# A change to a kernel

A Trainium2 kernel in raw Bass for eight cores. Each change is traced through the code before it is run; then its result is given, and at the end why.

## The inputs

From the reference program:

~~~python
D_MODEL = 2048
BATCH = 8
SEQ = 2048
DEPTH = 1
DEC_BATCH = 16
DEC_SEQ = 32
PAST_LEN = 2048
CHUNK = 64
D_M = D_MODEL // 2
H_M = 4
DH_M = D_M // H_M
D_H = D_MODEL // 2
DH_H = 128
H_H = D_H // DH_H
CONV_W = 4
D_FF = 4 * D_MODEL
EPS = 1e-6
kernel_name = "hybrid_mlstm_hgrn2_streaming_step"
def setup_inputs(seed: int = 0) -> dict:
    key = jax.random.key(seed)
    ks = jax.random.split(key, 24)
    _, n_in = _split_points()
    nrm = jax.random.normal
    b_if = jnp.concatenate([
        0.1 * nrm(ks[7], (DEPTH, H_M)),
        jnp.broadcast_to(jnp.linspace(3.0, 6.0, H_M), (DEPTH, H_M)) + 0.1 * nrm(ks[8], (DEPTH, H_M)),
    ], axis=-1)
    return {
        "x_prompt": nrm(ks[0], (BATCH, SEQ, D_MODEL), jnp.float32),
        "x_sample": nrm(ks[1], (DEC_BATCH, DEC_SEQ, D_MODEL), jnp.float32),
        "cache_mlstm_conv": nrm(ks[2], (DEPTH, DEC_BATCH, CONV_W - 1, 2 * D_M), jnp.float32),
        "state_mlstm_C": 0.3 * nrm(ks[3], (DEPTH, DEC_BATCH, H_M, DH_M, DH_M), jnp.float32),
        "state_mlstm_n": 0.3 * nrm(ks[4], (DEPTH, DEC_BATCH, H_M, DH_M), jnp.float32),
        "state_mlstm_m": 0.5 * nrm(ks[5], (DEPTH, DEC_BATCH, H_M), jnp.float32),
        "state_hgrn_S": 0.3 * nrm(ks[6], (DEPTH, DEC_BATCH, H_H, DH_H, DH_H), jnp.float32),
        "g_mix": 1.0 + 0.02 * nrm(ks[9], (DEPTH, D_MODEL)),
        "w_in": nrm(ks[10], (DEPTH, D_MODEL, n_in)) * D_MODEL ** -0.5,
        "b_if": b_if,
        "w_conv": nrm(ks[11], (DEPTH, CONV_W, 2 * D_M)) * CONV_W ** -0.5,
        "b_conv": 0.02 * nrm(ks[12], (DEPTH, 2 * D_M)),
        "g_mnorm": 1.0 + 0.02 * nrm(ks[13], (DEPTH, H_M, DH_M)),
        "g_hnorm": 1.0 + 0.02 * nrm(ks[14], (DEPTH, D_H)),
        "hgrn_lb_logits": 0.5 * nrm(ks[15], (DEPTH + 1, D_H)),
        "w_branch_a": nrm(ks[16], (DEPTH, D_M, D_MODEL)) * D_M ** -0.5,
        "w_branch_b": nrm(ks[17], (DEPTH, D_H, D_MODEL)) * D_H ** -0.5,
        "w_out": nrm(ks[18], (DEPTH, D_MODEL, D_MODEL)) * D_MODEL ** -0.5,
        "g_ffn": 1.0 + 0.02 * nrm(ks[19], (DEPTH, D_MODEL)),
        "w_ff1": nrm(ks[20], (DEPTH, D_MODEL, D_FF)) * D_MODEL ** -0.5,
        "w_ff2": nrm(ks[21], (DEPTH, D_FF, D_MODEL)) * D_FF ** -0.5,
        "g_final": 1.0 + 0.02 * nrm(ks[22], (D_MODEL,)),
    }
~~~

## The kernel

This version passes the check below. Parts that the changes do not touch are left out, as marked.

~~~python
import numpy as np
from contextlib import ExitStack
import concourse.bass as bass
import concourse.mybir as mybir
from concourse.bass_utils import run_bass_kernel_spmd
F32 = mybir.dt.float32
BF16 = mybir.dt.bfloat16
AF = mybir.ActivationFunctionType
ALU = mybir.AluOpType
D = 2048
NCORE = 8
SEQ = 2048
EPS = 1e-6
C_QK, C_V, C_OM, C_IF, C_FH, C_IH, C_QH, C_GH, C_GA, C_GB = 0, 2048, 3072, 4096, 4104, 5128, 6152, 7176, 8200, 10248
NPART = 4
NHALF = 6
PAGE = 256
U_K, U_Q, U_V, U_QH, U_IH, U_FH, U_OM, U_GH, U_P3, U_OUT, U_FF = 0, 2, 4, 6, 8, 10, 12, 14, 16, 28, 32
CO_ID, CO_MNEG, CO_M01, CO_SEL, CO_BM = 0, 128, 256, 384, 896
CW = 900
PO_GMIX, PO_GFFN, PO_GHN, PO_GMN, PO_WCONV, PO_BCONV, PO_LBL, PO_BIF = 0, 16, 32, 40, 48, 112, 128, 144
PW = 146
class Res:
    __slots__ = ("name", "lw", "rd", "excl")
    def __init__(self, name, excl=False):
        self.name = name
        self.lw = None
        self.rd = {}
        self.excl = excl
class Sched:
    def __init__(self, nc, es):
        self.nc = nc
        self.es = es
        self.eng = {"pe": nc.tensor, "act": nc.scalar, "dve": nc.vector, "pool": nc.gpsimd, "sp": nc.sync}
        self.sem = {}
        self.cnt = {}
        for e in ("pe", "act", "dve"):
            self.sem[e] = es.enter_context(nc.semaphore("sem_" + e))
            self.cnt[e] = 0
        self.seen = {e: {} for e in self.eng}
        self.dsem = {}
        self.dcnt = {}
    def _wait(self, e, tok):
        key, sem, val = tok
        if self.seen[e].get(key, 0) >= val:
            return
        self.eng[e].wait_ge(sem, val)
        self.seen[e][key] = val
    def _deps(self, e, reads, writes):
        deps = {}
        def add(tok):
            if tok is None:
                return
            key = tok[0]
            if key == e and e == "pe":
                return
            if key not in deps or deps[key][2] < tok[2]:
                deps[key] = tok
# ... lines 59 to 66 left out
    def _commit(self, tok, reads, writes):
        for r in reads:
            r.rd[tok[0]] = tok
        for r in writes:
            r.lw = tok
            r.rd = {}
    def op(self, e, fn, reads=(), writes=()):
        writes = list(writes) + [r for r in reads if r.excl]
        reads = [r for r in reads if not r.excl]
        self._deps(e, reads, writes)
        ins = fn()
        self.cnt[e] += 1
        ins.then_inc(self.sem[e], 1)
        tok = (e, self.sem[e], self.cnt[e])
        self._commit(tok, reads, writes)
        return tok
    def dma(self, q, semname, out, in_, reads=(), writes=()):
        if semname not in self.dsem:
            self.dsem[semname] = self.es.enter_context(self.nc.semaphore("dq_" + semname))
            self.dcnt[semname] = 0
        key = "dma_" + semname
        if self.dcnt[semname]:
            self._wait(q, (key, self.dsem[semname], self.dcnt[semname]))
        self._deps(q, reads, writes)
        ins = self.eng[q].dma_start(out=out, in_=in_)
        self.dcnt[semname] += 16
        ins.then_inc(self.dsem[semname], 16)
        tok = (key, self.dsem[semname], self.dcnt[semname])
        self._commit(tok, reads, writes)
        return tok
    def finish(self):
        toks = [(e, self.sem[e], self.cnt[e]) for e in ("pe", "act", "dve") if self.cnt[e] > 0]
        toks += [("dma_" + n, s, self.dcnt[n]) for n, s in self.dsem.items() if self.dcnt[n] > 0]
        for e in ("pe", "act", "dve", "sp"):
            for t in toks:
                if t[0] != e:
                    self._wait(e, t)
class Buf:
    def __init__(self, name, tensor, nbytes):
        self.t = tensor
        self.nbytes = nbytes
        self.pages = [Res(f"{name}.{i}") for i in range((nbytes + PAGE - 1) // PAGE)]
    def v(self, off, dt, *shape):
        return View(self, off, dt, shape)
# ... lines 111 to 132 left out
    def __getitem__(self, k):
        return self.ap[k]
    def p(self, i=None, j=None):
        if i is None:
            lo, hi = self.off, self.off + self.nb
        else:
            lo = self.off + i * self.step
            hi = self.off + (i + 1 if j is None else j) * self.step
        return self.buf.pages[lo // PAGE:(hi + PAGE - 1) // PAGE]
def build_program():
    nc = bass.Bass("TRN2", target_bir_lowering=False)
    es = ExitStack()
    dt_in = lambda name, shape: nc.dram_tensor(name, list(shape), F32, kind="ExternalInput").ap()
    dt_out = lambda name, shape: nc.dram_tensor(name, list(shape), F32, kind="ExternalOutput").ap()
# ... lines 147 to 149 left out
    cC = dt_in("cC", (2, 128, 2048))
    cn = dt_in("cn", (2, 128, 8))
    cm = dt_in("cm", (4, 2))
    cS = dt_in("cS", (2, 128, 1024))
# ... lines 154 to 161 left out
    o_C_p = dt_out("o_C_p", (128, 2048))
    o_n_p = dt_out("o_n_p", (128, 8))
    o_m_p = dt_out("o_m_p", (4, 1))
    o_S_p = dt_out("o_S_p", (128, 1024))
    o_conv_s = dt_out("o_conv_s", (128, 96))
    o_C_s = dt_out("o_C_s", (2, 128, 2048))
    o_n_s = dt_out("o_n_s", (2, 128, 8))
    o_m_s = dt_out("o_m_s", (4, 2))
    o_S_s = dt_out("o_S_s", (2, 128, 1024))
    es.enter_context(nc.allow_non_contiguous_dma(reason="blocked scratch layouts"))
    def buf(name, nbytes):
        return Buf(name, es.enter_context(nc.sbuf_tensor(name, [128, nbytes // 4], F32)), nbytes)
    def sb(name, dt, *shape):
        n = 4 if dt == F32 else 2
        for s in shape:
            n *= s
        return buf(name, (n + 3) // 4 * 4).v(0, dt, *shape)
    wslot = [sb(f"wslot{i}", BF16, 8, 512) for i in range(NHALF)]
    b_xt, b_uh, b_ht, b_hg, b_aa = buf("xt", 32768), buf("uh", 16384), buf("ht", 16384), buf("hg", 16384), buf("aa", 16384)
    b_rr = buf("rr", 30720)
    Cm = sb("Cm", F32, 4, 2, 256)
    Cbf = sb("Cbf", BF16, 4, 2, 256)
    Sm = sb("Sm", F32, 8, 128)
    Sbf = sb("Sbf", BF16, 8, 128)
    nm = sb("nm", F32, 4, 2)
# ... lines 187 to 202 left out
    ones5 = sb("ones5", BF16, 2)
    ones_f = sb("ones_f", F32, 128)
    wif = sb("wif", BF16, 16, 8)
    lb_t, oml_t, noml_t = sb("lb_t", F32, 8), sb("oml_t", F32, 8), sb("noml_t", F32, 8)
# ... lines 207 to 211 left out
    Pt0 = sb("Pt0", BF16, 4, 128)
    gtm = sb("gtm", F32, 4, 16)
    decb = sb("decb", F32, 4, 4)
    sm = sb("sm", F32, 8, 4)
    den_sb = sb("den_sb", F32, 8)
    ssq4 = sb("ssq4", F32, 5, 4)
    aref = sb("aref", F32, 3, 4)
    psb = [es.enter_context(nc.psum_tensor(f"psb{i}", [128, 512], F32)) for i in range(8)]
    PB = [[Res(f"psbank{b}", excl=True)] for b in range(8)]
    def PSF(bank, off, n, parts=128):
        return psb[bank][0:parts, off:off + n]
    def PSB(bank, off, n, parts=128):
        return psb[bank][0:parts, :].bitcast(BF16)[:, off:off + n]
    S = Sched(nc, es)
    act_e, dve_e, pe_e = nc.scalar, nc.vector, nc.tensor
    dres = {}
    def DR(*key):
        if key not in dres:
            dres[key] = Res(str(key))
        return [dres[key]]
    def ACT(out, in_, func, reads, writes, **kw):
        return S.op("act", lambda: act_e.activation(out=out, in_=in_, func=func, **kw), reads, writes)
    def ACOPY(out, in_, reads, writes):
        return S.op("act", lambda: act_e.copy(out=out, in_=in_), reads, writes)
    def VCOPY(out, in_, reads, writes):
        return S.op("dve", lambda: dve_e.tensor_copy(out=out, in_=in_), reads, writes)
    def TT(out, in0, in1, op, reads, writes):
        return S.op("dve", lambda: dve_e.tensor_tensor(out=out, in0=in0, in1=in1, op=op), reads, writes)
    def TS(out, in0, s1, s2, op0, op1, reads, writes):
        if op1 is None:
            return S.op("dve", lambda: dve_e.tensor_scalar(out=out, in0=in0, scalar1=s1, scalar2=None, op0=op0), reads, writes)
        return S.op("dve", lambda: dve_e.tensor_scalar(out=out, in0=in0, scalar1=s1, scalar2=s2, op0=op0, op1=op1), reads, writes)
    def STT(out, in0, scalar, in1, op0, op1, reads, writes):
        return S.op("dve", lambda: dve_e.scalar_tensor_tensor(out=out, in0=in0, scalar=scalar, in1=in1, op0=op0, op1=op1), reads, writes)
    def SCAN(out, d0, d1, init, op0, op1, reads, writes):
        return S.op("dve", lambda: dve_e.tensor_tensor_scan(out=out, data0=d0, data1=d1, initial=init, op0=op0, op1=op1), reads, writes)
    def MEMSET(ap, val, writes):
        return S.op("dve", lambda: dve_e.memset(ap, val), (), writes)
    def MM(groups, reads, writes):
        def fn():
            ins = None
            for out, pairs in groups:
                n = len(pairs)
                for i, (l, r) in enumerate(pairs):
                    ins = pe_e.matmul(out, lhsT=l, rhs=r, start=(i == 0), stop=(i == n - 1))
            return ins
        return S.op("pe", fn, reads, writes)
    def TR(items, reads, writes):
        def fn():
            ins = None
            for out, in_, ident in items:
                ins = pe_e.transpose(out=out, in_=in_, identity=ident)
            return ins
        return S.op("pe", fn, reads, writes)
    tiles = [dict(kind="p", id=t, LB=128, NB=4, TT=512) for t in range(4)]
    TS_ = dict(kind="s", id=4, LB=32, NB=2, TT=64)
    for T in tiles + [TS_]:
        t, LB, NB, TT_ = T["id"], T["LB"], T["NB"], T["TT"]
        dr = lambda n, shape, dt: nc.dram_tensor(f"{n}{t}", list(shape), dt, kind="Internal").ap()
        T["kS"], T["qS"], T["qhS"] = (dr(n, (NB, 128, 8, LB), BF16) for n in ("kS", "qS", "qhS"))
        T["vS"], T["iS"] = (dr(n, (TT_, 1024), BF16) for n in ("vS", "iS"))
        T["fS"] = dr("fS", (NB, 128, 8, LB), F32)
        T["gS"] = dr("gS", (4, 2, TT_), F32)
        if T["kind"] == "p" and t > 0:
            T["hS"] = dr("hS", (128, 16, 512), BF16)
        p = T["kind"] == "p"
        T["hm"] = b_hg.v(0, BF16, 8, 512) if p else hgs.buf.v(0, BF16, 8, 64)
        T["oh"] = b_hg.v(8192, BF16, 8, 512) if p else hgs.buf.v(1024, BF16, 8, 64)
        T["hT"] = (b_ht.v(0, BF16, 16, 512), b_xt.v(16384, BF16, 16, 512), b_xt.v(0, BF16, 16, 512), b_ht.v(0, BF16, 16, 512), hTs)[t]
    P12U = [("V", 0), ("K", 0), ("V", 1), ("K", 1), ("QH", 0), ("Q", 0), ("QH", 1), ("Q", 1), ("IH", 0), ("IH", 1), ("FH", 0), ("FH", 1)]
    UB = {"K": U_K, "Q": U_Q, "V": U_V, "QH": U_QH, "IH": U_IH, "FH": U_FH}
    u12 = lambda lo, hi: [UB[k] + u for k, u in P12U[lo:hi]]
    u3, u4, uf = list(range(12, 28)), list(range(28, 32)), list(range(32, 64))
    fill = [(0, 4), (4, 8), (8, 12)]
    order = u12(0, 12) * 3
    for t in range(4):
        order += u3 + u4 + (u12(*fill[t]) if t < 3 else []) + uf
    ws = {"issued": 0, "next": 0}
    def ws_take(ids):
        i = ws["next"]
        assert order[i:i + len(ids)] == list(ids), (i, order[i:i + len(ids)], ids)
        while ws["issued"] < min(2 * len(order), 2 * i + NHALF):
            h = ws["issued"]
            s = h % NHALF
            if h == 2:
                S._deps("pool", ws["gate"], ())
            S.dma("pool", f"w{s}", wslot[s][:].rearrange("p a b -> p (a b)"), wu[order[h // 2], :, (h % 2) * 4096:(h % 2 + 1) * 4096],
                  (), wslot[s].p())
            ws["issued"] += 1
        ws["next"] += len(ids)
        out = []
        for m in range(len(ids)):
            lo, hi = wslot[(2 * (i + m)) % NHALF], wslot[(2 * (i + m) + 1) % NHALF]
            out.append((lambda kc, c0, c1, lo=lo, hi=hi: (lo if kc < 8 else hi)[:, kc % 8, c0:c1], lo.p() + hi.p()))
        return out
    lanes = {"a": [], "n": []}
    bg = {"acc": 0.0, "rate": 1.0, "last": "n"}
    def pull(only=None):
        names = [only] if only else (["n", "a"] if bg["last"] == "a" else ["a", "n"])
        for nm_ in names:
            q = lanes[nm_]
            while q:
                try:
                    next(q[0])
                    bg["last"] = nm_
                    return True
                except StopIteration:
                    q.pop(0)
        return False
    def tick():
        bg["acc"] += bg["rate"]
        while bg["acc"] >= 1.0:
            bg["acc"] -= 1.0
            if not pull():
                bg["acc"] = 0.0
    def drain(only=None):
        while pull(only):
            pass
    dbank = {"i": 0}
    def nbank():
        dbank["i"] = (dbank["i"] + 1) % 4
        return dbank["i"]
    xb = {"i": 0}
    def xbank():
        xb["i"] = (xb["i"] + 1) % 4
        return 4 + xb["i"]
    def dense_fm(wt, j, src, r_src, n, kcs=range(16), kw0=0):
        w, r_w = wt
        bank = nbank()
        MM([(PSF(bank, 0, n), [(w(kw0 + i, j * 128, (j + 1) * 128), src[:, kc, 0:n]) for i, kc in enumerate(kcs)])], r_w + r_src, PB[bank])
        return bank
    def tb_pages(v, k0, k1, t0, m):
        if v.step != 1024 or m != 128:
            return v.p(k0, k1)
        return [v.buf.pages[(v.off + kc * 1024 + t0 * 2) // PAGE] for kc in range(k0, k1)]
    def dense_tm(wt, src, t0, m):
        w, r_w = wt
        bank = nbank()
        MM([(PSF(bank, 0, 512, m), [(src[:, kc, t0:t0 + m], w(kc, 0, 512)) for kc in range(16)])], r_w + tb_pages(src, 0, 16, t0, m), PB[bank])
        return bank
    def norm_block(xap, r_x, LB, xn, sc, gcol, dst, t0):
        r_s = ssq.p()
        sq = ssq[0:LB, sc:sc + 1]
        ACT(xn[0:LB, :], xap, AF.Square, r_x, xn.p() + r_s, accum_out=sq)
        ACT(sq, sq, AF.Ln, r_s + eps_t.p(), r_s, scale=1.0 / D, bias=eps_t[0:LB, :])
        ACT(sq, sq, AF.Exp, r_s, r_s, scale=-0.5)
        TS(xn[0:LB, :], xap, sq, None, ALU.mult, None, r_x + r_s, xn.p())
        yield
        for half in range(2):
            bank = xbank()
            TR([(PSB(bank, c8 * 128, LB), xn[0:LB, (half * 8 + c8) * 128:(half * 8 + c8 + 1) * 128], ident_b[0:LB, 0:LB]) for c8 in range(8)],
               xn.p() + ident_b.p(), PB[bank])
            gb = par[:, gcol + half * 8:gcol + half * 8 + 8].unsqueeze(2).broadcast_to([128, 8, LB])
            TT(dst[:, half * 8:half * 8 + 8, t0:t0 + LB], PSB(bank, 0, 1024).rearrange("p (a c) -> p a c", a=8)[:, :, 0:LB], gb, ALU.mult,
               PB[bank] + par.p(), tb_pages(dst, half * 8, half * 8 + 8, t0, LB))
            if half == 0:
                yield
        yield
    def norm1(T, xviews, xnviews, blocks=None):
        LB = T["LB"] if T["kind"] == "p" else 64
        nb = 4 if T["kind"] == "p" else 1
        src = xp[T["id"] * 512:(T["id"] + 1) * 512, :] if T["kind"] == "p" else xs
        n = len(xviews)
        def load(b):
            xv = xviews[b % n]
            S.dma("sp", f"xl{b % n}", xv[0:LB, :], src[b * LB:(b + 1) * LB, :], (), xv.p())
        for b in range(min(n, nb)):
            load(b)
        yield
        yield
        for b in range(nb):
            xv = xviews[b % n]
            dst, t0 = (T["hT"], b * LB) if blocks is None else (blocks[b % 2], 0)
            yield from norm_block(xv[0:LB, :], xv.p(), LB, xnviews[b % len(xnviews)], b, PO_GMIX, dst, t0)
            if blocks is not None:
                S.dma("sp", f"hs{b % 2}", T["hS"][:, :, b * LB:(b + 1) * LB], dst[:], dst.p(), DR("H", T["id"], b))
            if b + n < nb:
                load(b + n)
                yield
        if T["kind"] == "p" and blocks is None and T["id"] > 0:
            S.dma("sp", "hs0", T["hS"].rearrange("p a b -> p (a b)"), T["hT"][:].rearrange("p a b -> p (a b)"), T["hT"].p(),
                  sum((DR("H", T["id"], b) for b in range(4)), []))
    def hload(t):
        T = tiles[t]
        T["hT"] = b_ht.v(0, BF16, 16, 512)
        S.dma("sp", "hld", T["hT"][:].rearrange("p a b -> p (a b)"), T["hS"].rearrange("p a b -> p (a b)"),
              sum((DR("H", t, b) for b in range(4)), []), T["hT"].p())
    def p12(ctxs, lo, hi, cvbuf, cvoff, nst, pre=None):
        stg = {"i": 0}
        cv = {"i": 0}
        for (kind, u) in P12U[lo:hi]:
            (wt,) = ws_take([UB[kind] + u])
            for T in ctxs:
                p = T["kind"] == "p"
                LB, NB, n, tid = T["LB"], T["NB"], T["TT"], T["id"]
                hT, r_hT = T["hT"], T["hT"].p()
                base = b_aa if p else hgs.buf
                stoff = (lambda k: k * 4096) if p else (lambda k: k * 1024)
                if kind in ("K", "Q", "QH"):
                    stg["i"] = (stg["i"] + 1) % nst
                    st = base.v(stoff(stg["i"]), BF16, NB, 4, LB)
                    late = []
                    for j in range(4):
                        bank = dense_fm(wt, j, hT, r_hT, n)
                        ps = PSF(bank, 0, n)
                        dst = st[:, :, j, :]
                        if kind == "QH":
                            ACOPY(dst, ps.rearrange("p (a b) -> p a b", a=NB), PB[bank], st.p())
                        else:
                            cv["i"] ^= 1
                            ns, sl = (1, 512) if p else (2, 32)
                            o = cvoff + cv["i"] * 4112
                            pad, acc = cvbuf.v(o, F32, ns, sl + 3), cvbuf.v(o + 2064, F32, ns, sl)
                            sg = cvbuf.v(cvoff + 8224, F32, ns, sl) if cv["i"] else rq.buf.v(0, F32, ns, sl)
                            hist = hist_p if p else hist_s
                            c16 = u * 4 + j + (0 if kind == "Q" else 8)
# ... lines 428 to 431 left out
                            VCOPY(tl[:, c16, :, :], pad[:, :, sl:sl + 3], pad.p(), tl.p(c16))
                            ACT(acc[:], pad[:, :, 3:3 + sl], AF.Identity, pad.p() + par.p(), acc.p(), scale=wc(3),
                                bias=par[:, PO_BCONV + c16:PO_BCONV + c16 + 1])
                            for ii in (2, 1, 0):
                                STT(acc[:], pad[:, :, ii:ii + sl], wc(ii), acc[:], ALU.mult, ALU.add, pad.p() + acc.p() + par.p(), acc.p())
                            def fin(acc=acc, sg=sg, dst=dst):
                                ACT(sg[:], acc[:], AF.Sigmoid, acc.p(), sg.p())
                                sp_ = lambda v: v[:].rearrange("p a b -> p (a b)").rearrange("p (a b) -> p a b", a=NB)
                                STT(dst, sp_(acc), 1.0 if kind == "Q" else 1.0 / 16.0, sp_(sg), ALU.mult, ALU.mult, acc.p() + sg.p(), st.p())
                            if late:
                                late.pop()()
                            late.append(fin)
                        if p:
# ... lines 445 to 447 left out
                    dd = T[{"K": "kS", "Q": "qS", "QH": "qhS"}[kind]]
                    S.dma("sp", f"st{'p' if p else 's'}{stg['i']}", dd[:, :, u * 4:u * 4 + 4, :].rearrange("b p c l -> p b (c l)"),
                          st[:].rearrange("p b c l -> p b (c l)"), st.p(), DR(kind, tid, u))
                elif kind in ("V", "IH"):
                    stg["i"] = (stg["i"] + 1) % nst
                    mb, m = (4, 128) if p else (1, 64)
                    st = base.v(stoff(stg["i"]), BF16, mb, 512)
                    for b in range(mb):
                        if pre is not None and (kind, u) == P12U[0]:
                            pre(b)
                        bank = dense_tm(wt, hT, b * m, m)
                        ACOPY(st[0:m, b, :], PSF(bank, 0, 512, m), PB[bank], st.p(b))
                        if p:
                            tick()
                    dd = T["vS" if kind == "V" else "iS"]
                    S.dma("sp", f"st{'p' if p else 's'}{stg['i']}", dd[:, u * 512:(u + 1) * 512].rearrange("(b p) n -> p b n", p=m),
                          st[0:m, :, :], st.p(), DR(kind, tid, u))
                else:
                    for jp in range(2):
                        stg["i"] = (stg["i"] + 1) % nst
                        st = base.v(stoff(stg["i"]), F32, NB, 2, LB)
                        for jj in range(2):
                            bank = dense_fm(wt, jp * 2 + jj, hT, r_hT, n)
                            ACT(st[:, :, jj, :], PSF(bank, 0, n).rearrange("p (a b) -> p a b", a=NB), AF.Sigmoid, PB[bank], st.p())
                            if p:
                                tick()
                        c0 = u * 4 + jp * 2
                        S.dma("sp", f"st{'p' if p else 's'}{stg['i']}", T["fS"][:, :, c0:c0 + 2, :].rearrange("b p c l -> p b (c l)"),
                              st[:].rearrange("p b c l -> p b (c l)"), st.p(), DR("FH", tid, u * 2 + jp))
            if (kind, u) == ("Q", 1):
                for T in ctxs:
                    p = T["kind"] == "p"
                    n, tid, hT = T["TT"], T["id"], T["hT"]
                    g = (b_aa.v(12288, F32, 2, 512) if p else rq.buf.v(0, F32, 2, 64))
                    for gi in range(2):
                        bank = nbank()
                        MM([(PSF(bank, 0, n, 4), [(wif[:, kc, gi * 4:gi * 4 + 4], hT[:, kc, 0:n]) for kc in range(16)])], wif.p() + hT.p(), PB[bank])
                        ACT(g[0:4, gi, :], PSF(bank, 0, n, 4), AF.Identity, PB[bank] + par.p(), g.p(), bias=par[0:4, PO_BIF + gi:PO_BIF + gi + 1])
                    S.dma("sp", f"gst{T['kind']}", T["gS"], g[0:4, :, :], g.p(), DR("G", tid))
                    if p:
                        T["rm_ready"]()
    R_KIN = 0
    rm_in = lambda b, LB: (b_rr.v((b % 2) * 8192, BF16, 8, LB), b_rr.v((b % 2) * 8192 + 2048, BF16, 8, LB), b_rr.v((b % 2) * 8192 + 4096, BF16, 1024))
    def rh_in(b, LB):
        o = ((b + (LB == 32)) % 2) * 8192
        return b_rr.v(o, BF16, 8, LB), b_rr.v(o + 2048, BF16, 1024), b_rr.v(o + 4096, F32, 8, LB)
    R_NEGM, R_T = 14336, 16384
    def rm_gates(T):
        LB, NB, n, tid = T["LB"], T["NB"], T["TT"], T["id"]
        p = T["kind"] == "p"
        row = lambda i, k=1: b_rr.v(R_T + i * 2048, F32, k, n)
        gv = b_rr.v(R_T, F32, 2, n)
        r1 = lambda i: b_rr.v(R_T + 4096 + i * 2048, F32, n)
        negM = b_rr.v(R_NEGM, F32, n)
        t1, F_, G_, M_, e1 = r1(0), r1(1), r1(2), r1(3), r1(4)
        rexp = b_rr.v(6144, F32, 4, 4)
        S.dma("sp", "gin", gv[0:4, :, :], T["gS"], DR("G", tid), gv.p())
        q = slice(0, 4)
        yield
        yield
        yield
        ACT(t1[q, :], gv[q, 1, :], AF.Abs, gv.p(), t1.p())
        ACT(t1[q, :], t1[q, :], AF.Exp, t1.p(), t1.p(), scale=-1.0)
        ACT(t1[q, :], t1[q, :], AF.Ln, t1.p() + ones_f.p(), t1.p(), bias=ones_f[q, 0:1])
        yield
        TS(F_[q, :], gv[q, 1, :], 0.0, None, ALU.min, None, gv.p(), F_.p())
        TT(t1[q, :], F_[q, :], t1[q, :], ALU.subtract, F_.p() + t1.p(), t1.p())
        yield
        if p:
            SCAN(F_[q, :], ones_f[q, 0:1].broadcast_to([4, n]), t1[q, :], 0.0, ALU.mult, ALU.add, ones_f.p() + t1.p(), F_.p())
        else:
            SCAN(F_[q, :], segs[q, 0:n], t1[q, :], 0.0, ALU.mult, ALU.add, segs.p() + t1.p(), F_.p())
# ... lines 520 to 522 left out
        else:
            for b in range(NB):
                cs = slice(b * LB, (b + 1) * LB)
                SCAN(M_[q, cs], G_[q, cs], G_[q, cs], m_ins[q, b:b + 1], ALU.max, ALU.max, G_.p() + m_ins.p(), M_.p())
        yield
        TS(negM[q, :], M_[q, :], -1.0, None, ALU.mult, None, M_.p(), negM.p())
        for b in range(NB):
            cs = slice(b * LB, (b + 1) * LB)
            if p:
# ... lines 532 to 559 left out
    def rm_load(T, b):
        LB, tid = T["LB"], T["id"]
        kin, qin, vin = rm_in(b, LB)
        S.dma("sp", f"kin{b % 2}", kin[:].rearrange("p c l -> p (c l)"), T["kS"][b].rearrange("p c l -> p (c l)"), DR("K", tid, 0) + DR("K", tid, 1), kin.p())
        S.dma("sp", f"qin{b % 2}", qin[:].rearrange("p c l -> p (c l)"), T["qS"][b].rearrange("p c l -> p (c l)"), DR("Q", tid, 0) + DR("Q", tid, 1), qin.p())
        S.dma("sp", f"vin{b % 2}", vin[0:LB, :], T["vS"][b * LB:(b + 1) * LB, :], DR("V", tid, 0) + DR("V", tid, 1), vin.p())
    def rm_block(T, b):
        LB, tid = T["LB"], T["id"]
        l = slice(0, LB)
# ... lines 569 to 642 left out
    def rh_load(T, b):
        LB, tid = T["LB"], T["id"]
        qh, iin, fin = rh_in(b, LB)
        S.dma("sp", f"qhin{b % 2}", qh[:].rearrange("p c l -> p (c l)"), T["qhS"][b].rearrange("p c l -> p (c l)"), DR("QH", tid, 0) + DR("QH", tid, 1), qh.p())
        S.dma("sp", f"iin{b % 2}", iin[0:LB, :], T["iS"][b * LB:(b + 1) * LB, :], DR("IH", tid, 0) + DR("IH", tid, 1), iin.p())
        S.dma("sp", f"fin{b % 2}", fin[:].rearrange("p c l -> p (c l)"), T["fS"][b].rearrange("p c l -> p (c l)"),
              sum((DR("FH", tid, i) for i in range(4)), []), fin.p())
    def rh_block(T, b):
        LB = T["LB"]
        l = slice(0, LB)
        MID = LB // 2 - 1
# ... lines 654 to 661 left out
        for u in range(2):
# ... lines 663 to 715 left out
            ACOPY(fu, o4, PB[6], r_f)
            for jj in range(4):
                j = j0 + jj
                STT(Sm[:, j, :], Sm[:, j, :], aref[:, 2, jj:jj + 1], PSF(7, jj * 128, 128), ALU.mult, ALU.add, Sm.p(j) + aref.p() + PB[7], Sm.p(j))
            S.op("dve", lambda: dve_e.tensor_reduce(out=ss[:, u, :], in_=e_[:].rearrange("p a b -> p b a"), axis=mybir.AxisListType.X, op=ALU.add),
                 e_.p(), ss.p(u))
            ACOPY(Sbf[:, j0:j0 + 4, :], Sm[:, j0:j0 + 4, :], Sm.p(j0, j0 + 4), Sbf.p(j0, j0 + 4))
            yield
        if T.get("sp"):
            yield
        MM([(PSF(5, 0, LB), [(ones_f[:, :], ss[:, 0, :]), (ones_f[:, :], ss[:, 1, :])])], ones_f.p() + ss.p(), PB[5])
        rs = b_rr.v(R_T + 13312, F32, LB)
        ACT(rs[:], PSF(5, 0, LB), AF.Ln, PB[5] + eps_t.p(), rs.p(), scale=1.0 / 1024.0, bias=eps_t[:, :])
        ACT(rs[:], rs[:], AF.Exp, rs.p(), rs.p(), scale=-0.5)
        for u in range(2):
            TT(T["oh"][:, 4 * u:4 * u + 4, b * LB:(b + 1) * LB], fin[:, 4 * u:4 * u + 4, :], rs[:].unsqueeze(1).broadcast_to([128, 4, LB]), ALU.mult,
               fin.p(4 * u, 4 * u + 4) + rs.p(), T["oh"].p(4 * u, 4 * u + 4))
        yield
    def rec_p(T):
        rm_load(T, 0)
        yield from rm_gates(T)
        for b in range(T["NB"]):
            if b + 1 < T["NB"]:
                rm_load(T, b + 1)
            elif T.get("rh_ok"):
                rh_load(T, 0)
            ok = T.get("rh_ok")
            yield from rm_block(T, b)
        while not T.get("rh_ok"):
            yield
        if not ok:
            rh_load(T, 0)
        for b in range(T["NB"]):
            if b + 1 < T["NB"]:
                rh_load(T, b + 1)
            yield from rh_block(T, b)
        if T["id"] == 3:
            S.dma("sp", "oCp", o_C_p, Cm[:].rearrange("p a b c -> p (a b c)"), Cm.p(), ())
            S.dma("sp", "onp", o_n_p, nm[:].rearrange("p a b -> p (a b)"), nm.p(), ())
            S.dma("sp", "oSp", o_S_p, Sm[:].rearrange("p a b -> p (a b)"), Sm.p(), ())
            S.dma("sp", "omp", o_m_p, m_in[0:4, 0:1], m_in.p(), ())
            S.dma("sp", "ocp", o_conv_p, hist_p[:].rearrange("p a b c -> p (a b c)"), hist_p.p(), ())
    def rec_s(T):
        yield from rm_gates(T)
        for b in range(T["NB"]):
            S.dma("sp", "Cin", Cm[:].rearrange("p a b c -> p (a b c)"), cC[b], (), Cm.p())
            S.dma("sp", "nin", nm[:].rearrange("p a b -> p (a b)"), cn[b], (), nm.p())
            S.dma("sp", "Sin", Sm[:].rearrange("p a b -> p (a b)"), cS[b], (), Sm.p())
            rm_load(T, b)
            rh_load(T, b)
            for _ in range(6):
                yield
            for h in range(4):
                ACOPY(Cbf[:, h, :, :], Cm[:, h, :, :], Cm.p(h), Cbf.p(h))
            ACOPY(nbf[:], nm[:], nm.p(), nbf.p())
            ACOPY(Sbf[:], Sm[:], Sm.p(), Sbf.p())
            yield
            yield from rm_block(T, b)
            yield from rh_block(T, b)
            S.dma("sp", "oCs", o_C_s[b], Cm[:].rearrange("p a b c -> p (a b c)"), Cm.p(), ())
            S.dma("sp", "ons", o_n_s[b], nm[:].rearrange("p a b -> p (a b)"), nm.p(), ())
            S.dma("sp", "oSs", o_S_s[b], Sm[:].rearrange("p a b -> p (a b)"), Sm.p(), ())
        S.dma("sp", "oms", o_m_s, m_out[0:4, 0:2], m_out.p(), ())
        S.dma("sp", "ocs", o_conv_s, tail_s[:].rearrange("p a b c -> p (a b c)"), tail_s.p(), ())
    def ctx_of(T):
        if T["kind"] == "p":
            return dict(T=T, n=512, LB=128, NB=4, x=b_xt.v(0, F32, 4, 2048), uT=b_uh.v(0, BF16, 16, 512), h2=b_uh.v(0, BF16, 16, 512),
                        aT=b_aa.v(0, BF16, 16, 512), sab=b_aa.v(0, F32, 8, 512), sg=b_rr.v(0, F32, 2, 512), tmp=b_rr.v(4096, F32, 2, 512),
                        src=xp[T["id"] * 512:(T["id"] + 1) * 512, :], dst=yp[T["id"] * 512:(T["id"] + 1) * 512, :], k=[0])
        return dict(T=T, n=64, LB=64, NB=1, x=b_rr.v(8192, F32, 1, 2048), uT=b_rr.v(16384, BF16, 16, 64), h2=b_rr.v(18432, BF16, 16, 64),
                    aT=b_rr.v(20480, BF16, 16, 64), sab=b_rr.v(22528, F32, 8, 64), sg=b_rr.v(24576, F32, 2, 64), tmp=b_rr.v(25088, F32, 2, 64),
                    src=xs, dst=ys, k=[0])
    def p3(ctxs, hook):
        for i, (kind, u) in enumerate((("OM", 0), ("OM", 1), ("GH", 0), ("GH", 1))):
            (wt,) = ws_take([U_OM + i])
            hook(i)
            for c in ctxs:
                T, n, sg, tmp = c["T"], c["n"], c["sg"], c["tmp"]
                for j in range(4):
                    bank = dense_fm(wt, j, T["hT"], T["hT"].p(), n)
                    ps = PSF(bank, 0, n)
                    c["k"][0] ^= 1
                    k, ch = c["k"][0], u * 4 + j
                    ACT(sg[:, k, :], ps, AF.Sigmoid, PB[bank], sg.p(k))
                    if kind == "OM":
                        STT(T["hm"][:, ch, :], T["hm"][:, ch, :], par[:, PO_GMN + ch:PO_GMN + ch + 1], sg[:, k, :], ALU.mult, ALU.mult,
                            T["hm"].p(ch) + par.p() + sg.p(k), T["hm"].p(ch))
                    else:
                        TT(tmp[:, k, :], ps, sg[:, k, :], ALU.mult, PB[bank] + sg.p(k), tmp.p(k))
                        STT(T["oh"][:, ch, :], T["oh"][:, ch, :], par[:, PO_GHN + ch:PO_GHN + ch + 1], tmp[:, k, :], ALU.mult, ALU.mult,
                            T["oh"].p(ch) + par.p() + tmp.p(k), T["oh"].p(ch))
                    if T["kind"] == "p":
                        tick()
        for q in range(4):
# ... lines 810 to 820 left out
            for c in ctxs:
                T, n, sab, tmp, uT = c["T"], c["n"], c["sab"], c["tmp"], c["uT"]
                for j in range(4):
# ... lines 824 to 828 left out
                    if T["kind"] == "p":
                        tick()
    def tm_add(c, wt, nb, b, src, junk=None):
        LB, x = c["LB"], c["x"]
        bank = dense_tm(wt, src, b * LB, LB)
        xa = x[0:LB, b, nb * 512:(nb + 1) * 512]
        px = x.buf.v(x.off + b * 8192 + nb * 2048, F32, 512).p()
        TT(xa, PSF(bank, 0, 512, LB), xa, ALU.add, PB[bank] + px, px)
        if junk is not None:
            k4 = b if c["T"]["kind"] == "p" else 4
            ACT(junk[0:LB, 0:512], xa, AF.Square, px, junk.p() + ssq4.p(), accum_out=ssq4[0:LB, k4, nb:nb + 1])
    def tm_units(ctxs, ids, key, last, done=None, junk=None):
        for nb in range(2 if last else 4):
            (wt,) = ws_take([ids[nb]])
            for c in ctxs:
                for b in range(c["NB"]):
                    tm_add(c, wt, nb, b, c[key], junk)
                    if c["T"]["kind"] == "p":
                        tick()
        if last:
            wts = ws_take(ids[2:4])
            for c in ctxs:
                for b in range(c["NB"]):
                    for nb in (2, 3):
                        tm_add(c, wts[nb - 2], nb, b, c[key], junk)
                        if c["T"]["kind"] == "p":
                            tick()
                    if done is not None:
                        done(c, b)
    def xload(c, b):
        LB = c["LB"]
        S.dma("sp", f"xr{c['T']['kind']}{b}", c["x"][0:LB, b, :], c["src"][b * LB:(b + 1) * LB, :], (), c["x"].p(b))
    def norm2(c, b):
        LB = c["LB"]
        xn = b_aa.v(8192 + (b % 2) * 4096, BF16, 2048)
        sc = 8 + b if c["T"]["kind"] == "p" else 12
        yield from norm_block(c["x"][0:LB, b, :], c["x"].p(b), LB, xn, sc, PO_GFFN, c["h2"], b * LB)
    def ff(ctxs, done, junk=None):
        for part in range(NPART):
            base = U_FF + part * 8
            for i in range(4):
                (wt,) = ws_take([base + i])
                for c in ctxs:
                    n, aT = c["n"], c["aT"]
                    if c["T"]["kind"] == "s" and part == 0 and i == 0:
                        drain("n")
                    for j in range(4):
                        bank = dense_fm(wt, j, c["h2"], c["h2"].p(), n)
                        ps = PSF(bank, 0, n)
                        ACT(rq[:, 0:n], ps, AF.Relu, PB[bank], rq.p())
                        ACT(aT[:, i * 4 + j, :], rq[:, 0:n], AF.Square, rq.p(), aT.p(i * 4 + j))
                        if c["T"]["kind"] == "p":
                            tick()
            tm_units(ctxs, list(range(base + 4, base + 8)), "aT", part == NPART - 1, done, junk if part == NPART - 1 else None)
    def final_norm(c, b, gf, junk, chunk=False):
        LB, sc = c["LB"], (4 + b if c["T"]["kind"] == "p" else 13)
        k4 = b if c["T"]["kind"] == "p" else 4
        xbp, r_x, r_s = c["x"][0:LB, b, :], c["x"].p(b), ssq.p()
        sq = ssq[0:LB, sc:sc + 1]
        while lanes["a"] and not chunk:
            yield
        if chunk:
# ... lines 891 to 894 left out
        ACT(sq, sq, AF.Exp, r_s, r_s, scale=-0.5)
# ... lines 896 to 905 left out
    x0v = [b_xt.v(0, F32, 2048), b_xt.v(8192, F32, 2048), b_rr.v(0, F32, 2048), b_rr.v(8192, F32, 2048)]
# ... lines 907 to 917 left out
    def pre0(b):
# ... lines 919 to 926 left out
        MEMSET(hist_p[:], 0.0, hist_p.p())
        MEMSET(ones_f[:], 1.0, ones_f.p())
        MEMSET(ones5[:], 1.0, ones5.p())
        MEMSET(segm[:], 1.0, segm.p())
# ... lines 931 to 939 left out
        TT(oml_t[:], par[:, PO_LBL:PO_LBL + 8], par[:, PO_LBL + 8:PO_LBL + 16], ALU.subtract, par.p(), oml_t.p())
        ACT(lb_t[:], oml_t[:], AF.Sigmoid, oml_t.p(), lb_t.p())
        TS(oml_t[:], lb_t[:], -1.0, 1.0, ALU.mult, ALU.add, lb_t.p(), oml_t.p())
        TS(noml_t[:], oml_t[:], -1.0, None, ALU.mult, None, oml_t.p(), noml_t.p())
        S.dma("sp", "cconv", hist_s[:].rearrange("p a b c -> p (a b c)"), cconv, (), hist_s.p())
        S.dma("sp", "cm", m_ins[0:4, 0:2], cm, (), m_ins.p())
        lanes["a"].append(init_states())
        lanes["n"].append(norm1(tiles[1], [b_rr.v(0, F32, 2048), b_rr.v(8192, F32, 2048)], [b_rr.v(16384, BF16, 2048), b_rr.v(20480, BF16, 2048)]))
    def init_states():
        for v in (Cbf, nbf, nm, m_in, Cm, Sbf, Sm, Pt0):
            MEMSET(v[:], 0.0, v.p())
            yield
    def start_rec(T):
        lanes["a"].append(rec_p(T))
    for T in tiles + [TS_]:
        T["rm_ready"] = lambda: None
    for t in (1, 2):
        tiles[t]["sp"] = True
    tiles[0]["rm_ready"] = lambda: start_rec(tiles[0])
    p12([tiles[0]], 0, 12, b_uh, 0, 3, pre0)
    tiles[0]["rh_ok"] = True
    drain("n")
    lanes["n"].append(norm1(tiles[2], [b_hg.v(8192, F32, 2048)], [b_uh.v(12288, BF16, 2048)]))
    p12([tiles[1]], 0, 12, b_uh, 0, 3)
    drain("n")
    p12([tiles[2]], 0, 12, b_uh, 0, 3)
    drain()
    gfv, junkv = b_rr.v(8192, F32, 2048), b_rr.v(16384, BF16, 2048)
    def load_gf(v):
        S.dma("sp", "gf", v[:], gfin_d.partition_broadcast(128), (), v.p())
    def gf_gen():
        load_gf(gfv)
        yield
    for t in range(4):
        T = tiles[t]
        ctxs = [ctx_of(T)] + ([ctx_of(TS_)] if t == 3 else [])
        c0 = ctxs[0]
        def hook(i):
            if i in (2, 4, 7, 10):
                if i == 2:
                    drain("n")
                xload(c0, (2, 4, 7, 10).index(i))
            if i == 5 and t == 3:
                xload(ctxs[1], 0)
            if i == 0 and t == 0:
                bl = [b_rr.v(20480, BF16, 16, 128), b_rr.v(24576, BF16, 16, 128)]
                lanes["a"].append(norm1(tiles[3], [b_rr.v(8192, F32, 2048)], [b_rr.v(16384, BF16, 2048)], bl))
                lanes["a"].append(norm1(TS_, [b_rr.v(8192, F32, 2048)], [b_rr.v(16384, BF16, 2048)]))
        p3(ctxs, hook)
        drain()
        if t < 3:
            hload(3)
        if t == 2:
            tiles[3]["rh_ok"] = False
            lanes["a"].append(rec_p(tiles[3]))
            lanes["a"].append(rec_s(TS_))
        tm_units(ctxs, u4, "uT", True, lambda c, b: lanes["n"].append(norm2(c, b)))
        if t < 3:
            p12([tiles[3], TS_], fill[t][0], fill[t][1], b_rr, 0, 2)
        if t < 2:
            hload(t + 1)
            tiles[t + 1]["rh_ok"] = True
            lanes["a"].append(rec_p(tiles[t + 1]))
        tiles[3]["rh_ok"] = True
        if t < 3:
            drain("n")
            lanes["a"].append(gf_gen())
            ff(ctxs, lambda c, b: lanes["n"].append(final_norm(c, b, gfv, junkv)))
            drain("a")
        else:
            for _ in range(16):
# ... lines 1011 to 1013 left out
            def fin(c, b):
                for _ in final_norm(c, b, gf, junk, True):
                    pass
            ff(ctxs, fin, junk)
    S.finish()
    assert ws["next"] == len(order)
    es.close()
    return nc
def _consts():
    c = np.zeros((128, CW), np.float32)
    c[:, CO_ID:CO_ID + 128] = np.eye(128, dtype=np.float32)
    s = np.arange(128)[:, None]
    l = np.arange(128)[None, :]
    c[:, CO_MNEG:CO_MNEG + 128] = np.where(s <= l, 0.0, -30000.0)
    c[:, CO_M01:CO_M01 + 128] = (s <= l).astype(np.float32)
    for h in range(4):
        c[h, CO_SEL + h * 128:CO_SEL + (h + 1) * 128] = 1.0
        c[h, CO_BM + h] = 1.0
    return c
# ... lines 1033 to 1050 left out
_NC_CACHE = {}
def kernel(x_prompt, x_sample, cache_mlstm_conv, state_mlstm_C, state_mlstm_n, state_mlstm_m, state_hgrn_S,
# ... lines 1053 to 1093 left out
    C_ = lambda a, n: a.reshape(n, 128, 4, 2, 256).transpose(0, 2, 4, 3, 1).reshape(1, n, 4, 256, 256)
    n_ = lambda a, n: a.reshape(n, 128, 4, 2).transpose(0, 2, 3, 1).reshape(1, n, 4, 256)
    S_ = lambda a, n: a.reshape(n, 128, 8, 128).transpose(0, 2, 1, 3).reshape(1, n, 8, 128, 128)
# ... lines 1097 to 1107 left out
~~~

## The check

Each version is built for the chip and then run in the instruction-level simulator with its race detector on. The run must end, and the outputs must be finite and agree with the reference within bounds. A version can fail by a data race, a semaphore race, a deadlock, NaN or inf, wrong values, a read of memory that it has not written, or a refusal by the build. The simulator fills memory that was never written with NaN and refuses most reads of bytes that still belong to an earlier tile. The race detector takes semaphore waits and drains, with what follows from them, as order. Queue order serves between TensorE's matmuls and transposes, except in the row-tile case below; on another engine it does not order a compute instruction's write after an earlier compute instruction's read, whatever the distance. It also counts as data races, when nothing orders them, two engines on one PSUM bank and 32-partition quadrant, reads included; two matmuls from different row tiles of one tiling mode into one bank and quadrant; and two Pool instructions in which different Q7 cores both read or both write the same 16 partitions, the cores being counted from each operand's start partition. A wait on an engine's compute instruction covers its earlier compute instructions. Most reads of SBUF or PSUM bytes last written under another tensor's name are refused, padding included.

## Change 1, to the kernel above

~~~diff
--- before.py
+++ after.py
@@ -215,6 +215,7 @@
     sm = sb("sm", F32, 8, 4)
     den_sb = sb("den_sb", F32, 8)
     ssq4 = sb("ssq4", F32, 5, 4)
+    rexp = sb("rexp", F32, 4, 4)
     aref = sb("aref", F32, 3, 4)
     psb = [es.enter_context(nc.psum_tensor(f"psb{i}", [128, 512], F32)) for i in range(8)]
     PB = [[Res(f"psbank{b}", excl=True)] for b in range(8)]
@@ -282,7 +283,7 @@
     UB = {"K": U_K, "Q": U_Q, "V": U_V, "QH": U_QH, "IH": U_IH, "FH": U_FH}
     u12 = lambda lo, hi: [UB[k] + u for k, u in P12U[lo:hi]]
     u3, u4, uf = list(range(12, 28)), list(range(28, 32)), list(range(32, 64))
-    fill = [(0, 4), (4, 8), (8, 12)]
+    fill = [(0, 5), (5, 9), (9, 12)]
     order = u12(0, 12) * 3
     for t in range(4):
         order += u3 + u4 + (u12(*fill[t]) if t < 3 else []) + uf
@@ -349,6 +350,10 @@
         bank = nbank()
         MM([(PSF(bank, 0, 512, m), [(src[:, kc, t0:t0 + m], w(kc, 0, 512)) for kc in range(16)])], r_w + tb_pages(src, 0, 16, t0, m), PB[bank])
         return bank
+    def sigm(out, in_, r_in, tmp, r_out):
+        ACT(tmp, in_, AF.Exp, r_in, r_out, scale=-1.0)
+        ACT(tmp, tmp, AF.Ln, r_out + ones_f.p(), r_out, bias=ones_f[:, 0:1])
+        ACT(out, tmp, AF.Exp, r_out, r_out, scale=-1.0)
     def norm_block(xap, r_x, LB, xn, sc, gcol, dst, t0):
         r_s = ssq.p()
         sq = ssq[0:LB, sc:sc + 1]
@@ -377,8 +382,8 @@
             S.dma("sp", f"xl{b % n}", xv[0:LB, :], src[b * LB:(b + 1) * LB, :], (), xv.p())
         for b in range(min(n, nb)):
             load(b)
-        yield
-        yield
+        for _ in range(4):
+            yield
         for b in range(nb):
             xv = xviews[b % n]
             dst, t0 = (T["hT"], b * LB) if blocks is None else (blocks[b % 2], 0)
@@ -387,7 +392,10 @@
                 S.dma("sp", f"hs{b % 2}", T["hS"][:, :, b * LB:(b + 1) * LB], dst[:], dst.p(), DR("H", T["id"], b))
             if b + n < nb:
                 load(b + n)
-                yield
+                if n == 1:
+                    yield
+                    yield
+                    yield
         if T["kind"] == "p" and blocks is None and T["id"] > 0:
             S.dma("sp", "hs0", T["hS"].rearrange("p a b -> p (a b)"), T["hT"][:].rearrange("p a b -> p (a b)"), T["hT"].p(),
                   sum((DR("H", T["id"], b) for b in range(4)), []))
@@ -396,17 +404,19 @@
         T["hT"] = b_ht.v(0, BF16, 16, 512)
         S.dma("sp", "hld", T["hT"][:].rearrange("p a b -> p (a b)"), T["hS"].rearrange("p a b -> p (a b)"),
               sum((DR("H", t, b) for b in range(4)), []), T["hT"].p())
-    def p12(ctxs, lo, hi, cvbuf, cvoff, nst, pre=None):
+    def p12(ctxs, lo, hi, cvbuf, cvoff, nst, pre=None, at=None):
         stg = {"i": 0}
         cv = {"i": 0}
-        for (kind, u) in P12U[lo:hi]:
+        for ui, (kind, u) in enumerate(P12U[lo:hi]):
+            if at is not None and ui in at:
+                at[ui]()
             (wt,) = ws_take([UB[kind] + u])
             for T in ctxs:
                 p = T["kind"] == "p"
                 LB, NB, n, tid = T["LB"], T["NB"], T["TT"], T["id"]
                 hT, r_hT = T["hT"], T["hT"].p()
                 base = b_aa if p else hgs.buf
-                stoff = (lambda k: k * 4096) if p else (lambda k: k * 1024)
+                stoff = (lambda k: k * 4096) if p else (lambda k: (k % 2) * 1024)
                 if kind in ("K", "Q", "QH"):
                     stg["i"] = (stg["i"] + 1) % nst
                     st = base.v(stoff(stg["i"]), BF16, NB, 4, LB)
@@ -435,7 +445,7 @@
                             for ii in (2, 1, 0):
                                 STT(acc[:], pad[:, :, ii:ii + sl], wc(ii), acc[:], ALU.mult, ALU.add, pad.p() + acc.p() + par.p(), acc.p())
                             def fin(acc=acc, sg=sg, dst=dst):
-                                ACT(sg[:], acc[:], AF.Sigmoid, acc.p(), sg.p())
+                                sigm(sg[:], acc[:], acc.p(), sg[:], sg.p())
                                 sp_ = lambda v: v[:].rearrange("p a b -> p (a b)").rearrange("p (a b) -> p a b", a=NB)
                                 STT(dst, sp_(acc), 1.0 if kind == "Q" else 1.0 / 16.0, sp_(sg), ALU.mult, ALU.mult, acc.p() + sg.p(), st.p())
                             if late:
@@ -468,7 +478,7 @@
                         st = base.v(stoff(stg["i"]), F32, NB, 2, LB)
                         for jj in range(2):
                             bank = dense_fm(wt, jp * 2 + jj, hT, r_hT, n)
-                            ACT(st[:, :, jj, :], PSF(bank, 0, n).rearrange("p (a b) -> p a b", a=NB), AF.Sigmoid, PB[bank], st.p())
+                            sigm(st[:, :, jj, :], PSF(bank, 0, n).rearrange("p (a b) -> p a b", a=NB), PB[bank], st[:, :, jj, :], st.p())
                             if p:
                                 tick()
                         c0 = u * 4 + jp * 2
@@ -487,9 +497,11 @@
                     if p:
                         T["rm_ready"]()
     R_KIN = 0
-    rm_in = lambda b, LB: (b_rr.v((b % 2) * 8192, BF16, 8, LB), b_rr.v((b % 2) * 8192 + 2048, BF16, 8, LB), b_rr.v((b % 2) * 8192 + 4096, BF16, 1024))
+    rm_in = lambda b, LB: (b_rr.v(b * 8192, BF16, 8, LB), b_rr.v(b * 8192 + 512, BF16, 8, LB), b_rr.v(b * 8192 + 1024, BF16, 1024)) if LB == 32 else (b_rr.v((b % 2) * 8192, BF16, 8, LB), b_rr.v((b % 2) * 8192 + 2048, BF16, 8, LB), b_rr.v((b % 2) * 8192 + 4096, BF16, 1024))
     def rh_in(b, LB):
-        o = ((b + (LB == 32)) % 2) * 8192
+        o = (b % 2) * 8192
+        if LB == 32:
+            return b_rr.v(o + 3072, BF16, 8, LB), b_rr.v(o + 3584, BF16, 1024), b_rr.v(o + 5632, F32, 8, LB)
         return b_rr.v(o, BF16, 8, LB), b_rr.v(o + 2048, BF16, 1024), b_rr.v(o + 4096, F32, 8, LB)
     R_NEGM, R_T = 14336, 16384
     def rm_gates(T):
@@ -500,7 +512,6 @@
         r1 = lambda i: b_rr.v(R_T + 4096 + i * 2048, F32, n)
         negM = b_rr.v(R_NEGM, F32, n)
         t1, F_, G_, M_, e1 = r1(0), r1(1), r1(2), r1(3), r1(4)
-        rexp = b_rr.v(6144, F32, 4, 4)
         S.dma("sp", "gin", gv[0:4, :, :], T["gS"], DR("G", tid), gv.p())
         q = slice(0, 4)
         yield
@@ -741,6 +752,8 @@
                 rh_load(T, 0)
             ok = T.get("rh_ok")
             yield from rm_block(T, b)
+        if T["id"] == 3:
+            c_io((o_C_p, o_n_p), 0)
         while not T.get("rh_ok"):
             yield
         if not ok:
@@ -750,31 +763,34 @@
                 rh_load(T, b + 1)
             yield from rh_block(T, b)
         if T["id"] == 3:
-            S.dma("sp", "oCp", o_C_p, Cm[:].rearrange("p a b c -> p (a b c)"), Cm.p(), ())
-            S.dma("sp", "onp", o_n_p, nm[:].rearrange("p a b -> p (a b)"), nm.p(), ())
-            S.dma("sp", "oSp", o_S_p, Sm[:].rearrange("p a b -> p (a b)"), Sm.p(), ())
+            s_io(o_S_p, 0)
             S.dma("sp", "omp", o_m_p, m_in[0:4, 0:1], m_in.p(), ())
             S.dma("sp", "ocp", o_conv_p, hist_p[:].rearrange("p a b c -> p (a b c)"), hist_p.p(), ())
+    def c_io(out, src):
+        if out is not None:
+            S.dma("sp", "oC", out[0], Cm[:].rearrange("p a b c -> p (a b c)"), Cm.p(), ())
+            S.dma("sp", "on", out[1], nm[:].rearrange("p a b -> p (a b)"), nm.p(), ())
+        if src is not None:
+            S.dma("sp", "Cin", Cm[:].rearrange("p a b c -> p (a b c)"), cC[src], (), Cm.p())
+            S.dma("sp", "nin", nm[:].rearrange("p a b -> p (a b)"), cn[src], (), nm.p())
+    def s_io(out, src):
+        S.dma("sp", "oS", out, Sm[:].rearrange("p a b -> p (a b)"), Sm.p(), ())
+        if src is not None:
+            S.dma("sp", "Sin", Sm[:].rearrange("p a b -> p (a b)"), cS[src], (), Sm.p())
     def rec_s(T):
-        yield from rm_gates(T)
-        for b in range(T["NB"]):
-            S.dma("sp", "Cin", Cm[:].rearrange("p a b c -> p (a b c)"), cC[b], (), Cm.p())
-            S.dma("sp", "nin", nm[:].rearrange("p a b -> p (a b)"), cn[b], (), nm.p())
-            S.dma("sp", "Sin", Sm[:].rearrange("p a b -> p (a b)"), cS[b], (), Sm.p())
+        for b in range(2):
             rm_load(T, b)
             rh_load(T, b)
-            for _ in range(6):
-                yield
+        yield from rm_gates(T)
+        for b in range(2):
             for h in range(4):
                 ACOPY(Cbf[:, h, :, :], Cm[:, h, :, :], Cm.p(h), Cbf.p(h))
             ACOPY(nbf[:], nm[:], nm.p(), nbf.p())
+            yield from rm_block(T, b)
+            c_io((o_C_s[b], o_n_s[b]), 1 if b == 0 else None)
             ACOPY(Sbf[:], Sm[:], Sm.p(), Sbf.p())
-            yield
-            yield from rm_block(T, b)
             yield from rh_block(T, b)
-            S.dma("sp", "oCs", o_C_s[b], Cm[:].rearrange("p a b c -> p (a b c)"), Cm.p(), ())
-            S.dma("sp", "ons", o_n_s[b], nm[:].rearrange("p a b -> p (a b)"), nm.p(), ())
-            S.dma("sp", "oSs", o_S_s[b], Sm[:].rearrange("p a b -> p (a b)"), Sm.p(), ())
+            s_io(o_S_s[b], 1 if b == 0 else None)
         S.dma("sp", "oms", o_m_s, m_out[0:4, 0:2], m_out.p(), ())
         S.dma("sp", "ocs", o_conv_s, tail_s[:].rearrange("p a b c -> p (a b c)"), tail_s.p(), ())
     def ctx_of(T):
@@ -860,7 +876,8 @@
         S.dma("sp", f"xr{c['T']['kind']}{b}", c["x"][0:LB, b, :], c["src"][b * LB:(b + 1) * LB, :], (), c["x"].p(b))
     def norm2(c, b):
         LB = c["LB"]
-        xn = b_aa.v(8192 + (b % 2) * 4096, BF16, 2048)
+        t = c["T"]["id"]
+        xn = b_rr.v(20480 + (b % 2) * 4096, BF16, 2048) if t < 2 else b_aa.v(12288 - (b % 2) * (4096 if t > 2 else 0), BF16, 2048)
         sc = 8 + b if c["T"]["kind"] == "p" else 12
         yield from norm_block(c["x"][0:LB, b, :], c["x"].p(b), LB, xn, sc, PO_GFFN, c["h2"], b * LB)
     def ff(ctxs, done, junk=None):
@@ -944,7 +961,6 @@
         S.dma("sp", "cconv", hist_s[:].rearrange("p a b c -> p (a b c)"), cconv, (), hist_s.p())
         S.dma("sp", "cm", m_ins[0:4, 0:2], cm, (), m_ins.p())
         lanes["a"].append(init_states())
-        lanes["n"].append(norm1(tiles[1], [b_rr.v(0, F32, 2048), b_rr.v(8192, F32, 2048)], [b_rr.v(16384, BF16, 2048), b_rr.v(20480, BF16, 2048)]))
     def init_states():
         for v in (Cbf, nbf, nm, m_in, Cm, Sbf, Sm, Pt0):
             MEMSET(v[:], 0.0, v.p())
@@ -956,7 +972,8 @@
     for t in (1, 2):
         tiles[t]["sp"] = True
     tiles[0]["rm_ready"] = lambda: start_rec(tiles[0])
-    p12([tiles[0]], 0, 12, b_uh, 0, 3, pre0)
+    at0 = {3: lambda: lanes["n"].append(norm1(tiles[1], x0v[0:2], [b_uh.v(12288, BF16, 2048)]))}
+    p12([tiles[0]], 0, 12, b_uh, 0, 3, pre0, at0)
     tiles[0]["rh_ok"] = True
     drain("n")
     lanes["n"].append(norm1(tiles[2], [b_hg.v(8192, F32, 2048)], [b_uh.v(12288, BF16, 2048)]))
@@ -975,10 +992,10 @@
         ctxs = [ctx_of(T)] + ([ctx_of(TS_)] if t == 3 else [])
         c0 = ctxs[0]
         def hook(i):
-            if i in (2, 4, 7, 10):
-                if i == 2:
-                    drain("n")
-                xload(c0, (2, 4, 7, 10).index(i))
+            if i == 2:
+                drain("n")
+            if i in (4, 7, 10, 13):
+                xload(c0, (4, 7, 10, 13).index(i))
             if i == 5 and t == 3:
                 xload(ctxs[1], 0)
             if i == 0 and t == 0:
@@ -995,7 +1012,7 @@
             lanes["a"].append(rec_s(TS_))
         tm_units(ctxs, u4, "uT", True, lambda c, b: lanes["n"].append(norm2(c, b)))
         if t < 3:
-            p12([tiles[3], TS_], fill[t][0], fill[t][1], b_rr, 0, 2)
+            p12([tiles[3], TS_], fill[t][0], fill[t][1], b_rr, 0, 3)
         if t < 2:
             hload(t + 1)
             tiles[t + 1]["rh_ok"] = True
~~~

### Trace

1. The diff, in order.
 - `rexp` becomes its own 64-byte tensor; the `b_rr.v(6144, ...)` view inside `rm_gates` goes.
 - `fill` becomes (0,5),(5,9),(9,12); `order` is built from it.
 - `sigm` (Exp, Ln, Exp) replaces two Sigmoid calls.
 - `norm1`: four yields at the start; three after a reload when n == 1, none otherwise.
 - `p12`: an `at` argument; sample staging at `(k % 2) * 1024`.
 - `rm_in` and `rh_in` get LB == 32 layouts in `b_rr`.
 - `rec_p`, `rec_s`: state transfers move to `c_io` and `s_io`; the sample's `rm_load` and `rh_load` calls for both b precede `rm_gates`.
 - `norm2`: xn moves, to `b_rr` at 20480 for t < 2, else `b_aa`.
 - `norm1(tiles[1])` starts at unit 3, on `x0v[0:2]` and `b_uh` at 12288.
 - `hook`: xload at 4, 7, 10, 13. The fill `p12` gets nst = 3.

2. `rexp`: is it written under its name before a read? Its uses in `rm_gates` are partly left out. The printed change swaps a local view for an outer one of the same shape, so writer and reader move together. Growth is 64 bytes.

3. `fill` against `order`. `P12U` has 12 entries; the slices 0–4, 5–8, 9–11 cover each once, and `ws_take` asserts against the same list. Does tile 3's recurrence find its inputs? It is queued at t == 2, after indices 0–8: V, K, QH, Q and IH0. Gates are stored at Q1, index 7, at t == 1. IH1 and FH come at t == 2, before `rh_ok` is set. Order holds.

4. `sigm`: for FH the first ACT reads `PB[bank]` and writes st; the next two work in place on st with `r_out` in reads and writes. `_deps` is partly left out, but `add` skips same-engine tokens only for "pe", so ACT waits on itself. `ones_f` is memset in `pre0`, during the first unit. Exp, Ln, Exp of -x is the sigmoid. Closed.

5. Staging. Prompt slots 0, 4096, 8192 end at 12288; g sits at 12288 to 16384. At t == 2 xn is also at 12288, but Q1 belongs to t == 1, where xn lies in `b_rr` 20480–28672, clear of the conv scratch (ends 8224 + 2048 = 10272). Sample slots 0 and 2 share bytes, with semaphores sts0 and sts2; the page records order the second write after the first store's read. At t == 3, xn at 12288 or 8192 precedes aT, since `drain("n")` comes at the first sample ff unit; the prompt's earlier aT writes go to chunks 0–3 (0 to 4096). No clash.

6. `norm1(tiles[1])`: inputs at `b_xt` 0 and 8192, hT at 16384, xn at `b_uh` 12288 above the conv scratch. Loads wait for tile 0's reads through the pages. Fine. `norm1(tiles[2])` now takes 4 + 12 + 9 = 25 yields against 17, with x in `b_hg` 8192–16384, which is also tile 0's oh. Could `rh_block` write oh first? That depends on the yields of `rm_block`, which are left out; it stays open.

7. State transfers. `c_io((o_C_p, o_n_p), 0)` follows tile 3's last `rm_block`; it stores Cm, then loads cC[0] into the same pages, so the load waits for the store. Tile 3's `rh_block`, as printed, uses Sm, which `s_io` swaps later. In `rec_s`, b = 0 ends with a load for b = 1. Sound.

8. The sample layout, in bytes. `rm_in` for b = 0: kin 0–512, qin 512–1024, vin 1024–3072. `rh_in` for b = 0: qh 3072–3584; iin 3584–5632; fin at 5632, F32, 8 × 32 × 4 = 1024, to 6656. For b = 1 add 8192: kin 8192, qin 8704, vin 9216–11264, qh 11264–11776, iin 11776–13824, fin 13824–14848.

9. Does `rm_gates` stay clear of that? `R_NEGM, R_T = 14336, 16384`. The rows at R_T start at 16384. But `negM = b_rr.v(R_NEGM, F32, n)` with n = 64 covers 14336–14592, inside fin of b = 1. (14336 − 13824) / 128 = 4, so negM lies on chunks 4 and 5 of fin, on partitions 0–3.

10. Which write is last? `rec_s` issues `rh_load(T, b)` for b = 0 and 1, then `yield from rm_gates(T)`, which runs `TS(negM[q, :], M_[q, :], -1.0, ...)`. The page records order this write after the load, so there is no race; the load's bytes are replaced on every schedule. fin of b = 1 is not loaded again before `rh_block(T, 1)`. Both are views of one tensor, `rr`, so no foreign-name refusal comes. The earlier code loaded inside the b loop, after the gates, so the overlap did no such harm there.

11. What does `rh_block` then read? In place of sigmoids in (0, 1) it finds −M on four partitions of heads 4 and 5. M is a running maximum of G, seeded with m_ins, whose entries are 0.5 times a normal. G's own line is left out; as the usual i − F, with F a falling sum of log-sigmoids, M reaches about 2 or more over 32 steps. With lb = sigmoid of a logit difference near 0, the decay lb + (1 − lb)·(−M) is then negative. The decay's use is in left-out lines; the mid-block reference `MID`, `aref` and the Exp and Ln set suggest a logarithm. ScalarE's Ln of a negative number has no finite answer; the Trainium skill does not say what this table returns. With a NaN, the sum in `ss` spreads it to every channel of that position through `rs`; without one, the output is merely wrong.

12. Weighing. The overwrite in steps 9 and 10 is certain on every schedule and rests on printed lines; the yield question of step 6 is only possible. The forecast is a failure in the sample branch, most likely as NaN from the logarithm of a negative decay, with finite wrong values the close second.

Verdict before the run: it produces NaN or inf (chance of passing: 4 in 100).

### Result

The version produced NaN or inf.

~~~text
NonfiniteError: dt.float32@rr_set+3584:[[7680, 128], [1, 32]]_acted has 91 nan elements, 2.2216796875%
~~~

## Trying a fix

Steps 9 to 11 found it. The message's +3584 counts float32 elements: byte 14336 of `rr`, chunk 4 of `fin` for b = 1, where `negM` begins. [1, 32] is that chunk, and 91 of 4096 elements is the printed 2.2216796875%; negM's four partitions hold 128.

~~~diff
--- before.py
+++ after.py
@@ -502,5 +502,5 @@
         o = (b % 2) * 8192
         if LB == 32:
-            return b_rr.v(o + 3072, BF16, 8, LB), b_rr.v(o + 3584, BF16, 1024), b_rr.v(o + 5632, F32, 8, LB)
+            return b_rr.v(o + 3072, BF16, 8, LB), b_rr.v(o + 3584, BF16, 1024), b_rr.v(o + 5632 + (b % 2) * 768, F32, 8, LB)
         return b_rr.v(o, BF16, 8, LB), b_rr.v(o + 2048, BF16, 1024), b_rr.v(o + 4096, F32, 8, LB)
     R_NEGM, R_T = 14336, 16384
~~~

`fin` for b = 1 moves to bytes 14592 to 15616, between the sample's `negM`, which ends at 14592, and the rows at 16384. The prompt's `negM` and odd `fin` cover that range, so left-out block scratch is unlikely there. No allocation or semaphore is added. The yield count of step 6, and left-out scratch under the early sample loads, could still give wrong values; both look less likely than a pass. Chance of passing: 80 in 100.

The patched version passed the check.

The run confirms that `fin` for b = 1 at byte 14592 stays clear of all harmful writes in the simulator; the patched version was not run on a chip. The patch cures the fault and gives up nothing: both early `rh_load` calls stay. Issuing the b = 1 `rh_load` after `rm_gates` instead, with `fin` left at 13824, would spare `fin` but put the load over `negM`; whether `negM` is still read then lies in left-out lines. The forecast guessed at left-out scratch; the run met no wrong values from it.

## Why change 1 failed

The deciding rule comes from the code: bytes needed later must not be rewritten, and the page records only order the two writes. Before the change the layout kept the two apart: the sample `fin` lay at 12288–13312 for b = 0 and 4096–5120 for b = 1, clear of `R_NEGM`. `rec_s` also loaded after `rm_gates`, inside the b loop, so the gates stage could not write over a loaded `fin`. A chip would be harmed too, since the overwrite is ordered and real; what its Ln returns is not run.

The trace in hindsight. The forecast of NaN was right, but the last sentence of step 10 is false: the earlier code had no such overlap, since its sample `fin` ended at 13312 and its `vin` at 14336, so the new layout made the overlap, and loading before `rm_gates` let `negM` replace part of `fin`. Steps 9 and 10 decided it. Step 11 rested partly on left-out lines (`G_`, the use of the decay) and on a guess that M reaches about 2; the result settles that NaN arises there, though not the exact instruction. Step 6's open doubt about `norm1(tiles[2])` and `oh` is settled for the simulator by the patched version, which keeps those lines and passed. Step 4's placing of the `ones_f` memset in the first unit leaned on a partly printed `pre0`.

To carry over. When loads are moved ahead of a stage that uses scratch in the same buffer, add up the byte range of every early-loaded operand against each row that stage writes; page tracking orders the overwrite but does not save the data.
